# A change to a kernel

A Trainium2 kernel in raw Bass. Each change is traced through the code before it is run; then its result is given, and at the end why.

## The inputs

From the reference program:

~~~python
D_MODEL = 1024
BATCH = 1
SEQ = 256
DEPTH = 2
HEAD_DIM = 64
MIX_WIDTH = D_MODEL
MOBA_HEADS = 6
MLSTM_HEADS = 4
SWA_Q_HEADS = 6
SWA_KV_HEADS = 2
MOBA_WIDTH = MOBA_HEADS * HEAD_DIM
MLSTM_WIDTH = MLSTM_HEADS * HEAD_DIM
SWA_Q_WIDTH = SWA_Q_HEADS * HEAD_DIM
SWA_KV_WIDTH = SWA_KV_HEADS * HEAD_DIM
MOBA_BLOCK = 256
MOBA_TOPK = 3
MOBA_Q_CHUNK = 64
MLSTM_CHUNK = 64
CONV_WIDTH = 4
SWA_WINDOW = 128
ROPE_THETA = 10000.0
D_FF = 4 * D_MODEL
NORM_EPS = 1e-6
IN_SPLITS = (MOBA_WIDTH, MOBA_WIDTH, MOBA_WIDTH, SWA_Q_WIDTH, SWA_KV_WIDTH, SWA_KV_WIDTH, 2 * MLSTM_WIDTH, MLSTM_WIDTH, MLSTM_WIDTH, MLSTM_HEADS, MLSTM_HEADS)
IN_WIDTH = sum(IN_SPLITS)
GRID_W = 64
NA_HEADS = 8
NA_HEAD_DIM = 64
NA_WIN_ROWS = 8
NA_WIN_COLS = 16
NA_QCOL_BLOCK = NA_WIN_COLS
NA_KCOL_BLOCK = 2 * NA_WIN_COLS
SW_HEADS = 8
SW_KV_HEADS = 2
SW_HEAD_DIM = 64
SW_WINDOW = 128
SW_BLOCK = 128
REL_BUCKETS = 32
REL_MAX_DIST = 128
D_FF_2 = 2816
N_BRANCHES = 2
EPS = 1e-6
NEG = -1e30
def setup_inputs(seed=0):
    out = dict(first_inputs(seed))
    for name, value in second_inputs(seed + 1).items():
        if name != "x":
            out[name + "_2"] = value
    return out
def setup_inputs(seed=0):
    import zlib
    import numpy as np
    out = dict(_drawn_inputs(seed))
    spreads = {}
    factors = {'conv_b': 4.1,
     'igate_b': 8.0,
     'mlstm_norm': 4.509,
     'moba_q_norm': 8.0,
     'moba_k_norm': 8.0,
     'swa_q_norm': 8.0,
     'swa_k_norm': 8.0,
     'swa_sinks': 3.648,
     'ffn1_norm_2': 4.041,
     'mix_norm_2': 4.414,
     'b_gate_2': 8.0,
     'na_q_norm_2': 8.0,
     'na_k_norm_2': 8.0,
     'na_rpb_2': 8.0,
     'sw_q_norm_2': 8.0,
     'sw_k_norm_2': 8.0,
     'sw_sink_2': 8.0,
     't5_rel_table_2': 8.0,
     'ffn2_norm_2': 4.126}
    for name, (base, spread) in spreads.items():
        noise = np.random.default_rng([zlib.crc32(name.encode()), seed]).standard_normal(out[name].shape)
        drawn = base * np.exp(spread * noise) if base else spread * noise
        out[name] = __import__('jax').numpy.asarray(drawn.astype(out[name].dtype))
    for name, factor in factors.items():
        out[name] = (out[name] * factor).astype(out[name].dtype)
    return out
~~~

## The kernel

This version passes the check below. Parts that the changes do not touch are left out, as marked.

~~~python
from contextlib import ExitStack
import numpy as np
import concourse.bass as bass
from concourse import mybir
from concourse.alu_op_type import AluOpType as ALU
F32 = mybir.dt.float32
F32R = mybir.dt.float32r
ACT = mybir.ActivationFunctionType
X = mybir.AxisListType.X
P = 128
S = 256
T = S // P
D = 1024
DC = D // P
# ... lines 15 to 19 left out
FF1 = 4 * D
MOBA, LSTM, SWA, SWA_KV = 6, 4, 6, 2
# ... lines 22 to 33 left out
NA, SW, SW_KV = 8, 8, 2
NA_ROWS, NA_COLS = 8, 16
RPB_H, RPB_W = 2 * NA_ROWS - 1, 2 * NA_COLS - 1
WINDOW2 = 128
BUCKETS, MAX_DIST = 32, 128
FF2 = 2816
NAW, SWQW, SWKVW = NA * HD, SW * HD, SW_KV * HD
# ... lines 41 to 44 left out
ZVS = ZKS + SWKVW
ZG = ZVS + SWKVW
REL = 2 * S
# ... lines 48 to 51 left out
RAW, RING = 3, 4
PROBS = 4
TAIL = 3
AHEAD = 3
GROUP = 512
C_LN1, C_LN2, C_CONV, C_CONVB, C_IB, C_FB, C1 = 0, 8, 16, 32, 36, 37, 38
# ... lines 58 to 71 left out
OUT_ORDER = [0, 1, 2, 5, 6, 7, 3, 4]
def plan1():
    plan = []
# ... lines 75 to 81 left out
    plan = []
# ... lines 83 to 96 left out
PLAN1, PLAN2 = plan1(), plan2()
SLABS1, SLABS2 = len(PLAN1) // 2, len(PLAN2) // 2
USES1 = [len(range(s, SLABS1, RAW)) for s in range(RAW)]
USES2 = [len(range(s, SLABS2, RAW)) for s in range(RAW)]
class Book:
    def __init__(self):
        self.unit = 0
        self.made = 0
        self.fills = {}
        self.release = {}
        self.turns = 0
        self.marks = {}
    def fill(self, bank, released_by=None):
        n = self.fills[bank] = self.fills.get(bank, 0) + 1
        before = self.release.get(bank)
# ... lines 112 to 114 left out
        self.marks[name] = self.marks.get(name, 0) + n
        return self.marks[name]
def build(nc, a, out):
    ctx = ExitStack()
    with ctx:
# ... lines 120 to 126 left out
        def sem(name):
            return ctx.enter_context(nc.semaphore(name))
        x = sb("x_res", [P, T, D])
        work = sb("work", [P, 2048])
        a_hi = sb("a_hi", [P, DC, S], F32R)
        a_lo = sb("a_lo", [P, DC, S], F32R)
# ... lines 133 to 136 left out
        h_hi = sb("h_hi", [P, FF1 // P, S], F32R)
        h_lo = sb("h_lo", [P, FF1 // P, S], F32R)
# ... lines 139 to 142 left out
        ident = sb("ident", [P, P])
# ... lines 144 to 150 left out
        pcol = sb("pcol", [P, C1])
# ... lines 152 to 184 left out
        z2 = over("z2", [P, T, IN2])
# ... lines 186 to 215 left out
        acc = [ctx.enter_context(nc.psum_tensor(f"acc{i}", [P, GROUP], F32)) for i in range(4)]
        sc = [ctx.enter_context(nc.psum_tensor(f"sc{i}", [P, GROUP], F32)) for i in range(2)]
        tp = [ctx.enter_context(nc.psum_tensor(f"tp{i}", [P, GROUP], F32)) for i in range(2)]
        const_in = sem("const_in")
        x_in = sem("x_in")
        t5_dram = nc.dram_tensor("t5_by_distance", [SW, REL], F32).ap()
# ... lines 222 to 249 left out
        tp_full = [s["tp_full0"], s["tp_full1"]]
# ... lines 251 to 253 left out
        def wait(eng, what):
            if what is not None:
                eng.wait_ge(what[0], what[1])
# ... lines 257 to 259 left out
        def act_split(act, b, l, plan, slabs1, uses, to):
            while b.made < min(to, len(plan)):
                u = b.made
                name, chunks, c0, w = plan[u]
                n = len(chunks) * w
                j, slot = u // 2, (u // 2) % RAW
                if u % 2 == 0:
                    base = slabs1[slot]
                    act.wait_ge(slab_in[slot], (l * uses[slot] + base + j // RAW + 1) * 16)
                if u >= RING:
                    act.wait_ge(s["units_used"], u - RING + 1)
                nc.scalar.activation(w_hi[u % RING][:, 0:n], raw[slot][:, (u % 2) * HALF:(u % 2) * HALF + n],
                                     ACT.Copy).then_inc(s["unit_hi"], 1)
                b.made += 1
        def dve_split(dve, b, plan, to):
            while b.made < min(to, len(plan)):
                u = b.made
                name, chunks, c0, w = plan[u]
                n = len(chunks) * w
                slot = (u // 2) % RAW
                dve.wait_ge(s["unit_hi"], u + 1)
                nc.vector.tensor_tensor(w_lo[u % RING][:, 0:n], raw[slot][:, (u % 2) * HALF:(u % 2) * HALF + n],
                                        w_hi[u % RING][:, 0:n].bitcast(F32), ALU.subtract).then_inc(s["unit_lo"], 1)
                b.made += 1
                if u % 2:
                    dve.wait_ge(s["unit_lo"], u + 1)
                    dve.sem_inc(slab_free, 1)
        def products(b, plan, u, hi, lo, banks, first, last, shift, only=None):
            name, chunks, c0, w = plan[u]
            cols = min(w, GROUP)
            for i, c in enumerate(chunks):
                for t in range(T):
                    for n in range(w // cols):
# ... lines 293 to 300 left out
                        nc.tensor.matmul(o_, xh, wl, start=False, stop=False)
                        mm = nc.tensor.matmul(o_, xl, wh, start=False, stop=last and i == len(chunks) - 1)
# ... lines 303 to 309 stand in the diff
            to = [acc[i] for i in banks]
            tail = min(TAIL if len(banks) == 4 else 1, n_units)
            for n in range(n_units):
                if need is not None:
                    wait(pe, need(n))
                pe.wait_ge(s["unit_lo"], b.unit + n + 1)
                if n < n_units - tail:
                    products(b, plan, b.unit + n, hi, lo, to, n == 0, False, shift).then_inc(s["units_used"], 1)
            if tail == 1:
# ... lines 319 to 324 stand in the diff
                            mm.then_inc(s["units_used"], 1)
            b.unit += n_units
            for i in banks[:-1]:
                b.mark(f"acc_full{i}")
        def stream_done(b, banks, n_units):
            b.unit += n_units
            return [(acc_full[i], b.mark(f"acc_full{i}")) for i in banks[:-1]] + [(s["units_used"], b.unit)]
        def turn_fills(b):
            for f in range(DC // 2):
                b.turns += 1
                q = b.mark("tp") - 1
                bank = q % 2
# ... lines 337 to 371 stand in the diff
                ins = nc.scalar.activation(work[:, t * D:(t + 1) * D], x[:, t, :], ACT.Square,
# ... lines 373 to 375 left out
        def dve_norm(dve, b):
            n = b.mark("norm")
            dve.wait_ge(s["ssx_ready"], n)
            nc.vector.tensor_scalar(ms2[:, :], ss2[:, :], 1.0 / D, EPS, ALU.mult, ALU.add).then_inc(s["msx_ready"], 1)
# ... lines 380 to 382 left out
        def pool_norm(pool, b):
            n = b.mark("norm")
# ... lines 385 to 399 stand in the diff
        def layer_end(eng, name, b):
# ... lines 401 to 410 left out
        def _(sp):
# ... lines 412 to 440 left out
            with sp.Fori(0, DEPTH) as l:
                with sp.Fori(0, whole) as i:
                    for k in range(RAW):
                        src = a["slabs2"][bass.ds(l * SLABS2 + i * RAW + k, 1)].rearrange("o p n -> (o p) n")
                        sp.wait_ge(slab_free, l * SLABS2 + i * RAW + (done + k + 1 - RAW))
                        sp.dma_start(raw[k][:, :], src).then_inc(slab_in[k], 16)
                for k in range(SLABS2 - RAW * whole):
                    src = a["slabs2"][bass.ds(l * SLABS2 + (RAW * whole + k), 1)].rearrange("o p n -> (o p) n")
                    sp.wait_ge(slab_free, l * SLABS2 + (done + RAW * whole + k + 1 - RAW))
                    sp.dma_start(raw[k][:, :], src).then_inc(slab_in[k], 16)
                sp.wait_ge(slab_free, l * SLABS2 + (done + SLABS2))
                sp.sem_inc(streamed, 1)
# ... lines 453 to 467 stand in the diff
                for f in range(2):
                    bank, n, before = conv_fill(b)
                    wait(pe, before)
# ... lines 471 to 475 left out
                    mm.then_inc(tp_full[bank], 1)
# ... lines 477 to 506 left out
            def chunk_ready(n):
                if n == lstm_first:
                    pe.wait_ge(s["y_ready"], 1)
                    wait(pe, before)
                    for i in range(2):
                        for t in range(T):
                            mm = nc.tensor.transpose(tp[bank][:, i * S + t * P:i * S + (t + 1) * P],
# ... lines 514 to 529 stand in the diff
            pe_stream(pe, b, PLAN1, FF1 // P, h_hi, h_lo, range(4), released_x(b),
                      lambda n: (s["hid_lo"], n // 2 + 1) if n % 2 == 0 else None)
            b.mark("x_new", 4)
            pe.wait_ge(s["units_used"], b.unit)
# ... lines 534 to 579 left out
        HEADS1 = []
# ... lines 581 to 588 left out
        HEADS2 = []
# ... lines 590 to 653 left out
            def turn(i):
                bank, k, before = fills[i]["tp"]
                pe.wait_ge(s["prob_ready"], i + 1)
                wait(pe, before)
                blocks = 4 if full else 3
                src = prob[i % PROBS]
                for j in range(blocks):
                    frm = (j % 2) * 2 + j // 2 if full else j
                    mm = nc.tensor.transpose(tp[bank][:, j * P:(j + 1) * P], src[:, frm * P:(frm + 1) * P],
                                             ident[:, :])
                mm.then_inc(tp_full[bank], 1)
# ... lines 665 to 771 left out
        def act_heads(act, b, heads, split):
            fills = head_fills(b, heads)
            full = heads is HEADS2
            n = len(heads)
            tiles = [slice(0, S), slice(S, 2 * S)] if full else [slice(0, P), slice(P, 3 * P)]
            used = 2 * S if full else 3 * P
            probT = probT2 if full else probT1
            def exps(i):
                h, p = heads[i], i % PROBS
                if h["kind"] == "lstm":
                    act.wait_ge(s["d_seen"], h["h"] + 1)
                    for t in range(T):
                        m = gcol[:, t, 0, h["h"]:h["h"] + 1]
                        ins = nc.scalar.activation(prob[p][:, tiles[t]], prob[p][:, tiles[t]], ACT.Exp, bias=m,
                                                   scale=-1.0)
                    ins.then_inc(s["exp_done"], 1)
                    return
                soft = sum(g["kind"] != "lstm" for g in heads[:i + 1])
                act.wait_ge(s["score_seen"], soft)
                if h["sink"] is not None:
                    sk = sinks(heads)[:, h["sink"]:h["sink"] + 1]
                    nc.scalar.activation(esink[:, p, :], nmx[:, p, :], ACT.Exp, bias=sk)
                for t in range(T):
                    ins = nc.scalar.activation(prob[p][:, tiles[t]], prob[p][:, tiles[t]], ACT.Exp, scale=-1.0,
                                               bias=nmx[:, p, t:t + 1], accum_out=esum[:, p, t:t + 1])
                ins.then_inc(s["exp_done"], 1)
            def copy(i):
                bank, k, _ = fills[i]["tp"]
                act.wait_ge(tp_full[bank], k)
                nc.scalar.copy(probT[:, (i % 2) * GROUP:(i % 2) * GROUP + used], tp[bank][:, 0:used]).then_inc(s["probT_ready"], 1)
            def pair(i):
                h = heads[i]
                if h["kind"] == "lstm" or h["half"] == 0:
                    return
                bank, k, _ = fills[i]["o"]
                act.wait_ge(acc_full[bank], k)
                nc.scalar.activation(a_hi[:, h["chunk"], :], acc[bank][:, 0:S], ACT.Copy).then_inc(s["pair_hi"], 1)
            for i in range(n + 5):
                if n <= i < n + RING:
                    split(b.unit + i - n + 1)
                if i < n:
                    exps(i)
                if 3 <= i < n + 3:
                    copy(i - 3)
                if i >= 5:
                    pair(i - 5)
# ... lines 818 to 834 left out
        def act_layer1(act, l):
            b = Book()
# ... lines 837 to 846 stand in the diff
                if g == CONV_AFTER + 1:
                    for f in range(2):
                        bank, k, _ = conv_fill(b)
                        act.wait_ge(tp_full[bank], k)
# ... lines 851 to 857 stand in the diff
                for t in range(T):
                    wait(act, full[t])
                    nc.scalar.activation(z1[:, t, c0:c0 + w], acc[2 * (g % 2) + t][:, 0:w], ACT.Identity,
                                         scale=rstd[:, t:t + 1]).then_inc(s["z_act"], 1)
# ... lines 862 to 870 left out
            for f in range(5):
                bank, k, _ = heads_fill(b)
                act.wait_ge(tp_full[bank], k)
                copy_heads(hT1, kz1, f, 3, tp[bank], 2).then_inc(s["heads_t"], 1)
# ... lines 875 to 879 left out
            ins.then_inc(s["silu_conv"], 1)
# ... lines 881 to 902 stand in the diff
                if g >= 2:
                    act.wait_ge(s["act_ready"], g - 1)
                for t in range(T):
                    wait(act, full[t])
                    ins = nc.scalar.activation(act_out[g % 2][:, t, :], acc[2 * (g % 2) + t][:, 0:w], ACT.Relu,
                                               scale=rstd[:, t:t + 1])
                ins.then_inc(s["relu_out"], 1)
# ... lines 910 to 929 stand in the diff
                    gain = prow[:, 0:4 * HD].rearrange("p (y d) -> p y d", d=HD)
                    for t in range(T):
                        nc.vector.tensor_tensor(rope_gc[:, t], rope_c[:, t], gain, ALU.mult)
# ... lines 933 to 939 left out
                if g == QK_GROUP + 1:
                    dve.wait_ge(s["z_act"], 2 * (QK_GROUP + 1))
                    dve.wait_ge(s["tables_ready"], 1)
                    for h0, nh, y in TYPES1:
                        for t in range(T):
                            ins = nc.vector.tensor_tensor(by_head(qk[:, :, :])[:, t, h0:h0 + nh, :],
# ... lines 946 to 952 stand in the diff
                    tick(dve, b, dve_chain, nc.vector.tensor_reduce(ssq[:, 0:m].rearrange("p (t h) -> p t h", t=T),
                                                                    by_head(sq1[:, :, :]), X, ALU.add))
# ... lines 955 to 959 left out
            dve.wait_ge(tp_full[bank], k)
# ... lines 961 to 996 left out
            nc.vector.scalar_tensor_tensor(out=g_row[:, 1, :], in0=g_cum[:, :], scalar=-1.0, in1=g_m[:, :],
                                           op0=ALU.mult, op1=ALU.subtract).then_inc(s["gate_rows"], 1)
            for f in range(5):
                heads_fill(b)
            bank, k, _ = gcol_fill(b)
# ... lines 1002 to 1008 stand in the diff
                                                                   in1=den[:, :, :], op0=ALU.mult, op1=ALU.max))
            tick(dve, b, dve_chain, nc.vector.tensor_tensor(dabs[:, :, :], dabs[:, :, :], floor[:, :, :], ALU.max))
            tick(dve, b, dve_chain, nc.vector.reciprocal(drec[:, :, :], dabs[:, :, :]))
            dve.wait_ge(s["units_used"], b.unit)
            dve.wait_ge(acc_full[2], b.marks["acc_full2"])
            m = T * LSTM
            nc.vector.tensor_tensor(lstm_h[:, :, :].rearrange("p t (h d) -> p (t h) d", d=HD),
                                    acc[2][:, :].rearrange("p (m d) -> p m d", d=HD),
                                    drec[:, :, :].rearrange("p t h -> p (t h)").unsqueeze(2).broadcast_to([P, m, HD]),
                                    ALU.mult).then_inc(s["lstm_seen"], 1)
# ... lines 1019 to 1022 left out
            tick(dve, b, dve_chain, nc.vector.tensor_tensor(lstm_q[:, :, :], lstm_h[:, :, :], lstm_h[:, :, :], ALU.mult))
            tick(dve, b, dve_chain, nc.vector.tensor_reduce(ssq[:, 0:m].rearrange("p (t h) -> p t h", t=T),
# ... lines 1025 to 1051 stand in the diff
                nc.vector.tensor_tensor(r, r, r, ALU.mult).then_inc(s["act_ready"], 1)
                b.mark("act_ready")
# ... lines 1054 to 1061 stand in the diff
            b = Book()
            pool_norm(pool, b)
# ... lines 1064 to 1083 left out
        def pool_end(pool):
            pool.wait_ge(layer_done, 3)
            pool.sem_clear(range(min(nums), max(nums) + 1))
# ... lines 1087 to 1112 stand in the diff
                act_split(act, b, l, PLAN2, base, USES2, b.unit + n + AHEAD)
                full = stream_done(b, (0, 1), n)
# ... lines 1115 to 1119 left out
                for t in range(T):
                    wait(act, full[t])
                    ins = nc.scalar.activation(silu_out[:, t, 0:w], acc[t][:, 0:w], ACT.Silu, scale=rstd[:, t:t + 1])
                ins.then_inc(s["silu_done"], 1)
                if g:
                    act_hidden(act, b, g - 1, FG2[g - 1][1])
# ... lines 1126 to 1139 stand in the diff
                dve_split(dve, b, PLAN2, b.unit + n + AHEAD)
                stream_done(b, (0, 1), n)
                if g:
                    dve_hidden(dve, b, g - 1, FG2[g - 1][1])
                dve_split(dve, b, PLAN2, b.unit + n + AHEAD)
                full = stream_done(b, (2, 3), n)
                dve.wait_ge(s["silu_done"], b.mark("silu"))
                if g == 0:
                    dve.wait_ge(s["rstd_ready"], rn)
                for t in range(T):
                    wait(dve, full[t])
                    ins = nc.vector.scalar_tensor_tensor(out=act_out[g % 2][:, t, 0:w], in0=acc[2 + t][:, 0:w],
                                                         scalar=rstd[:, t:t + 1], in1=silu_out[:, t, 0:w],
# ... lines 1153 to 1160 stand in the diff
        def z2_released(g):
            if g < PLAIN2:
# ... lines 1163 to 1180 stand in the diff
                for f in range(7):
                    bank, n, before = heads_fill(b)
                    wait(pe, before)
                    for i, c in enumerate(TILES2[2 * f:2 * f + 2]):
                        for t in range(T):
                            mm = nc.tensor.transpose(tp[bank][:, i * S + t * P:i * S + (t + 1) * P],
# ... lines 1187 to 1202 stand in the diff
            b = Book()
# ... lines 1204 to 1216 stand in the diff
                n = len(by_columns("", D, c0, w))
                if g == HEADS_AFTER + 1:
                    for f in range(7):
                        bank, k, _ = heads_fill(b)
                        m = len(TILES2[2 * f:2 * f + 2])
                        act.wait_ge(tp_full[bank], k)
                        copy_heads(hT2, kz2, f, 4, tp[bank], m).then_inc(s["heads_t"], 1)
# ... lines 1224 to 1227 left out
                if g < PLAIN2:
                    wait(act, full[0])
                    nc.scalar.activation(z2[:, 0, c0:c0 + w], acc[2 * (g % 2)][:, 0:w], ACT.Identity,
                                         scale=rstd[:, 0:1]).then_inc(s["z_act"], 1)
                if g == PLAIN2 - 1:
                    act.wait_ge(s["z_act"], PLAIN2)
                    act.wait_ge(s["z_dve"], PLAIN2)
                    for h0, c1, m in RUNS2:
                        ins = nc.scalar.activation(sq2[:, :, h0 * HD:(h0 + m) * HD], z2[:, :, c1:c1 + m * HD],
# ... lines 1237 to 1251 stand in the diff
            layer_end(act, "act", b)
        def dve_layer2(dve, l):
            b = Book()
# ... lines 1255 to 1263 stand in the diff
            for g, (c0, w) in enumerate(IN2_GROUPS):
                n = len(by_columns("", D, c0, w))
                dve_split(dve, b, PLAN2, b.unit + n + AHEAD)
                full = stream_done(b, (2 * (g % 2), 2 * (g % 2) + 1), n)
# ... lines 1268 to 1293 left out
                if g == PLAIN2 + 1:
                    dve.wait_ge(s["rsh_ready"], 1)
                    for h0, c1, m in RUNS2:
                        zz = by_head(z2[:, :, c1:c1 + m * HD])
# ... lines 1298 to 1303 stand in the diff
                            ins = nc.vector.tensor_tensor(zz, zz, gain2[:, y:y + 1, :].broadcast_to([P, m, HD]),
                                                          ALU.mult)
                    ins.then_inc(s["normed"], 1)
            for f in range(7):
# ... lines 1308 to 1318 stand in the diff
                        c = ZG + (i // 2) * D + n * GROUP
                        to = work[:, t * D + n * GROUP:t * D + (n + 1) * GROUP] if i == 0 else act_out[0][:, t, :]
                        ins = nc.vector.tensor_tensor(to, acc[i + t][:, :], z2[:, t, c:c + GROUP], ALU.mult)
                    ins.then_inc(s[done], 1)
                dve.wait_ge(s["sw_out"], n + 1)
# ... lines 1324 to 1333 stand in the diff
            b = Book()
# ... lines 1335 to 1395 left out
    scale = np.array([-HD ** -0.5, 1, -HD ** -0.5, 1], f)
# ... lines 1397 to 1464 left out
~~~

## The check

Each version is built for the chip and then run in the instruction-level simulator with its race detector on. The run must end, and the outputs must be finite and agree with the reference within bounds. A version can fail by a data race, a semaphore race, a deadlock, NaN or inf, wrong values, a read of memory that it has not written, or a refusal by the build. The simulator fills memory that was never written with NaN and refuses most reads of bytes that still belong to an earlier tile. The race detector takes semaphore waits and drains, with what follows from them, as order. Queue order serves between TensorE's matmuls and transposes, except in the row-tile case below; on another engine it does not order a compute instruction's write after an earlier compute instruction's read, whatever the distance. It also counts as data races, when nothing orders them, two engines on one PSUM bank and 32-partition quadrant, reads included; two matmuls from different row tiles of one tiling mode into one bank and quadrant; and two Pool instructions in which different Q7 cores both read or both write the same 16 partitions, the cores being counted from each operand's start partition. A wait on an engine's compute instruction covers its earlier compute instructions. Most reads of SBUF or PSUM bytes last written under another tensor's name are refused, padding included.

## Change 1, to the kernel above

~~~diff
--- before.py
+++ after.py
@@ -303,7 +303,7 @@
                         if last and i == len(chunks) - 1 and bank != len(banks) - 1:
                             mm.then_inc(acc_full[acc.index(banks[bank])], 1)
             return mm
-        def pe_stream(pe, b, plan, n_units, hi, lo, banks, released_by, need=None, shift=0):
+        def pe_stream(pe, b, plan, n_units, hi, lo, banks, released_by, need=None, shift=0, late=None):
             for k, i in enumerate(banks):
                 _, before = b.fill(("acc", i), released_by[k])
                 wait(pe, before)
@@ -319,6 +319,8 @@
                 products(b, plan, b.unit + n, hi, lo, to, n == 0, True, shift).then_inc(s["units_used"], 1)
             else:
                 for bank in range(len(banks)):
+                    if bank == len(banks) - 1 and late is not None:
+                        late()
                     for n in range(n_units - tail, n_units):
                         mm = products(b, plan, b.unit + n, hi, lo, to, n == 0, n == n_units - 1, shift, bank)
                         if bank == len(banks) - 1:
@@ -337,35 +339,73 @@
                 n, before = b.fill(("tp", bank), (s["turn_lo"], b.turns))
                 yield f, bank, n, before, b.turns
         def pe_turn(pe, b, src, need):
-            for f, bank, n, before, k in turn_fills(b):
-                wait(pe, need(f))
-                wait(pe, before)
-                for i in range(2):
-                    for t in range(T):
+            fills = list(turn_fills(b))
+            def do(n):
+                for f, bank, _, before, k in fills[:n]:
+                    wait(pe, need(f))
+                    wait(pe, before)
+                    for i in range(2):
+                        for t in range(T):
+                            c = 2 * f + i
+                            mm = nc.tensor.transpose(tp[bank][:, i * S + t * P:i * S + (t + 1) * P],
+                                                     src(t, c), ident[:, :])
+                    mm.then_inc(tp_full[bank], 1)
+                del fills[:n]
+            return do
+        def turned(b, turn, per=2, last=None):
+            last = b.turns if last is None else last
+            def need(n):
+                c = n * per
+                if c in (2, 4):
+                    turn(1)
+                return (s["turn_lo"], last - 3 + c // 2)
+            return need
+        def act_turn(act, b, gain):
+            fills = list(turn_fills(b))
+            def do(n):
+                for f, bank, k, _, _ in fills[:n]:
+                    act.wait_ge(tp_full[bank], k)
+                    for i in range(2):
                         c = 2 * f + i
-                        mm = nc.tensor.transpose(tp[bank][:, i * S + t * P:i * S + (t + 1) * P],
-                                                 src(t, c), ident[:, :])
-                mm.then_inc(tp_full[bank], 1)
-        def turned(b):
-            return lambda n: (s["turn_lo"], b.turns - 3 + n)
-        def act_turn(act, b, gain):
-            for f, bank, n, before, k in turn_fills(b):
-                act.wait_ge(tp_full[bank], n)
-                for i in range(2):
-                    c = 2 * f + i
-                    g = 1.0 if gain is None else pcol[:, gain + c:gain + c + 1]
-                    ins = nc.scalar.activation(a_hi[:, c, :], tp[bank][:, i * S:(i + 1) * S], ACT.Identity, scale=g)
-                ins.then_inc(s["turn_hi"], 1)
+                        g = 1.0 if gain is None else pcol[:, gain + c:gain + c + 1]
+                        ins = nc.scalar.activation(a_hi[:, c, :], tp[bank][:, i * S:(i + 1) * S], ACT.Identity,
+                                                   scale=g)
+                    ins.then_inc(s["turn_hi"], 1)
+                del fills[:n]
+            return do
         def dve_turn(dve, b, gain):
-            for f, bank, n, before, k in turn_fills(b):
-                dve.wait_ge(s["turn_hi"], k)
-                for i in range(2):
-                    c = 2 * f + i
-                    g = 1.0 if gain is None else pcol[:, gain + c:gain + c + 1]
-                    ins = nc.vector.scalar_tensor_tensor(out=a_lo[:, c, :], in0=tp[bank][:, i * S:(i + 1) * S],
-                                                         scalar=g, in1=a_hi[:, c, :].bitcast(F32),
-                                                         op0=ALU.mult, op1=ALU.subtract)
-                ins.then_inc(s["turn_lo"], 1)
+            fills = list(turn_fills(b))
+            def do(n):
+                for f, bank, _, _, k in fills[:n]:
+                    dve.wait_ge(s["turn_hi"], k)
+                    for i in range(2):
+                        c = 2 * f + i
+                        g = 1.0 if gain is None else pcol[:, gain + c:gain + c + 1]
+                        ins = nc.vector.scalar_tensor_tensor(out=a_lo[:, c, :], in0=tp[bank][:, i * S:(i + 1) * S],
+                                                             scalar=g, in1=a_hi[:, c, :].bitcast(F32),
+                                                             op0=ALU.mult, op1=ALU.subtract)
+                    ins.then_inc(s["turn_lo"], 1)
+                del fills[:n]
+            return do
+        def act_next(b, split, turn):
+            split(b.unit + 1)
+            turn(2)
+            split(b.unit + 2)
+            turn(1)
+            split(b.unit + 3)
+            turn(1)
+        def dve_next(b, split, add, turn):
+            split(b.unit + 1)
+            if add is not None:
+                add(3)
+            turn(1)
+            if add is not None:
+                add(1)
+            turn(1)
+            split(b.unit + 2)
+            turn(1)
+            split(b.unit + 3)
+            turn(1)
         def act_norm(act, b, need):
             wait(act, need)
             for t in range(T):
@@ -385,15 +425,17 @@
             pool.wait_ge(s["msx_ready"], n)
             nc.gpsimd.tensor_tensor(rstd[:, :], ms2[:, :], half[:, 0:T], ALU.pow).then_inc(s["rstd_ready"], 1)
         def dve_add_x(dve, b, scale, n_units):
-            full = stream_done(b, range(4), n_units)
-            for n in range(2):
-                for t in range(T):
-                    i = n * T + t
-                    wait(dve, full[i])
+            banks = list(enumerate(stream_done(b, range(4), n_units)))
+            def do(k):
+                for i, full in banks[:k]:
+                    wait(dve, full)
+                    n, t = i // T, i % T
                     xs = x[:, t, n * GROUP:(n + 1) * GROUP]
                     nc.vector.scalar_tensor_tensor(out=xs, in0=acc[i][:, :], scalar=scale, in1=xs, op0=ALU.mult,
                                                    op1=ALU.add).then_inc(s["x_new"], 1)
                     b.mark("x_new")
+                del banks[:k]
+            return do
         def released_x(b):
             m = b.marks.get("x_new", 0)
             return [(s["x_new"], m + 1 + i) for i in range(4)]
@@ -453,15 +495,21 @@
             sp.wait_ge(x_final, 1)
             sp.dma_start(out.rearrange("o (t p) d -> p (o t) d", p=P), x[:, :, :]).then_inc(stored, 16)
             sp.wait_ge(stored, 16)
+        def x_need(b, to_come=0):
+            k = b.marks.get("x_new", 0) + to_come
+            return lambda f: (s["x_new"], k - 2 + 2 * (f // 2))
+        def x_chunk(t, c):
+            return x[:, t, c * P:(c + 1) * P]
         QK_GROUP = (QK1 * HD - 1) // GROUP
         CONV_AFTER = (ZXF + LSTM - 1) // GROUP + 1
         def pe_layer1(pe):
             b = Book()
-            pe_turn(pe, b, lambda t, c: x[:, t, c * P:(c + 1) * P], lambda f: None)
+            turn = pe_turn(pe, b, x_chunk, lambda f: None)
+            turn(2)
             for g, (c0, w) in enumerate(groups(IN1)):
                 pe_stream(pe, b, PLAN1, len(by_columns("", D, c0, w)), a_hi, a_lo,
                           [2 * (g % 2), 2 * (g % 2) + 1], [(s["z_act"], 2 * g + 1), (s["z_act"], 2 * g + 2)],
-                          turned(b) if g == 0 else None)
+                          turned(b, turn) if g == 0 else None)
                 if g != CONV_AFTER:
                     continue
                 pe.wait_ge(s["z_act"], 2 * CONV_AFTER)
@@ -514,16 +562,16 @@
                                                      lstm_h[:, t, i * P:(i + 1) * P], ident[:, :])
                     mm.then_inc(tp_full[bank], 1)
                 return (s["pair_lo"], min(n, lstm_first) + 1)
-            pe_stream(pe, b, PLAN1, DC, a_hi, a_lo, range(4), released_x(b), chunk_ready)
+            b_x = released_x(b)
+            turn = pe_turn(pe, b, x_chunk, x_need(b, 4))
+            pe_stream(pe, b, PLAN1, DC, a_hi, a_lo, range(4), b_x, chunk_ready, late=lambda: turn(1))
+            turn(1)
             b.mark("x_new", 4)
-            xn = b.marks["x_new"]
-            pe_turn(pe, b, lambda t, c: x[:, t, c * P:(c + 1) * P],
-                    lambda f: (s["x_new"], xn - 2 + 2 * (f // 2)))
             gs = groups(FF1)
             for g, (c0, w) in enumerate(gs):
                 pe_stream(pe, b, PLAN1, len(by_columns("", D, c0, w)), a_hi, a_lo,
                           [2 * (g % 2), 2 * (g % 2) + 1], [(s["relu_out"], g + 1)] * 2,
-                          turned(b) if g == 0 else None)
+                          turned(b, turn) if g == 0 else None)
                 if g:
                     pe_hidden(pe, b, g - 1, gs[g - 1][1])
             pe_hidden(pe, b, len(gs) - 1, gs[-1][1])
@@ -837,10 +885,10 @@
             act.dma_start(prow[:, 0:R1], a["prow1"][bass.ds(l, 1)].rearrange("o p n -> (o p) n")
                           .broadcast_to([P, R1])).then_inc(s["rows_in"], 16)
             zero = [0] * RAW
-            act_split(act, b, l, PLAN1, zero, USES1, 2)
+            def split(to):
+                act_split(act, b, l, PLAN1, zero, USES1, to)
             act.wait_ge(s["cols_ready"], 1)
-            act_turn(act, b, C_LN1)
-            act_split(act, b, l, PLAN1, zero, USES1, AHEAD)
+            act_next(b, split, act_turn(act, b, C_LN1))
             act_norm(act, b, None)
             for g, (c0, w) in enumerate(groups(IN1)):
                 n = len(by_columns("", D, c0, w))
@@ -851,7 +899,7 @@
                         nc.scalar.copy(xT[:, 2 * f:2 * f + 2, :], tp[bank][:, :].rearrange("p (c s) -> p c s", s=S))\
                             .then_inc(s["conv_seen"], 1)
                     gate_fill(b)
-                act_split(act, b, l, PLAN1, zero, USES1, b.unit + n + AHEAD)
+                split(b.unit + n + AHEAD)
                 full = stream_done(b, (2 * (g % 2), 2 * (g % 2) + 1), n)
                 if g == 0:
                     act.wait_ge(s["rstd_ready"], 1)
@@ -881,22 +929,21 @@
             gcol_fill(b)
             act.wait_ge(s["gcol_ready"], 1)
             nc.scalar.activation(floor[:, :, :], gcol[:, :, 1, :], ACT.Exp).then_inc(s["floor_ready"], 1)
-            act_heads(act, b, HEADS1, lambda to: act_split(act, b, l, PLAN1, zero, USES1, to))
-            act_split(act, b, l, PLAN1, zero, USES1, b.unit + OUT_ORDER.index(3) + AHEAD)
+            act_heads(act, b, HEADS1, split)
+            split(b.unit + OUT_ORDER.index(3) + AHEAD)
             bank, n, _, k = y_fill(b)
             act.wait_ge(tp_full[bank], n)
             nc.scalar.activation(a_hi[:, 3:5, :], tp[bank][:, :].rearrange("p (c s) -> p c s", s=S), ACT.Copy)\
                 .then_inc(s["pair_hi"], 1)
-            act_split(act, b, l, PLAN1, zero, USES1, b.unit + DC + AHEAD)
+            split(b.unit + DC)
             stream_done(b, range(4), DC)
             b.mark("x_new", 4)
-            act_turn(act, b, C_LN2)
+            act_next(b, split, act_turn(act, b, C_LN2))
             act_norm(act, b, (s["x_new"], b.marks["x_new"]))
-            act_split(act, b, l, PLAN1, zero, USES1, b.unit + RING)
             gs = groups(FF1)
             for g, (c0, w) in enumerate(gs):
                 n = len(by_columns("", D, c0, w))
-                act_split(act, b, l, PLAN1, zero, USES1, b.unit + n + AHEAD)
+                split(b.unit + n + AHEAD)
                 full = stream_done(b, (2 * (g % 2), 2 * (g % 2) + 1), n)
                 if g == 0:
                     act.wait_ge(s["rstd_ready"], 2)
@@ -910,20 +957,20 @@
                 if g:
                     act_hidden(act, b, g - 1, gs[g - 1][1])
             act_hidden(act, b, len(gs) - 1, gs[-1][1])
-            act_split(act, b, l, PLAN1, zero, USES1, len(PLAN1))
+            split(len(PLAN1))
             layer_end(act, "act", b)
         def dve_layer1(dve, l):
             b = Book()
             nc.vector.tensor_copy(pcol[:, 0:C1], pcol1[:, bass.ds(l, 1), :].rearrange("p o n -> p (o n)"))\
                 .then_inc(s["cols_ready"], 1)
             dve.wait_ge(s["cols_ready"], 1)
-            dve_split(dve, b, PLAN1, 2)
-            dve_turn(dve, b, C_LN1)
-            dve_split(dve, b, PLAN1, AHEAD)
+            def split(to):
+                dve_split(dve, b, PLAN1, to)
+            dve_next(b, split, None, dve_turn(dve, b, C_LN1))
             dve_norm(dve, b)
             for g, (c0, w) in enumerate(groups(IN1)):
                 n = len(by_columns("", D, c0, w))
-                dve_split(dve, b, PLAN1, b.unit + min(2, n) + AHEAD)
+                split(b.unit + min(2, n) + AHEAD)
                 if g == 1:
                     dve.wait_ge(const_in, 16 * n_const)
                     dve.wait_ge(s["rows_in"], 16)
@@ -946,7 +993,7 @@
                                                           by_head(z1[:, :, 0:QK1 * HD])[:, t, h0:h0 + nh, :],
                                                           rope_gc[:, t, y:y + 1, :].broadcast_to([P, nh, HD]), ALU.mult)
                     ins.then_inc(s["rope_a_ready"], 1)
-                dve_split(dve, b, PLAN1, b.unit + n + AHEAD)
+                split(b.unit + n + AHEAD)
                 if g == QK_GROUP + 1:
                     m = T * QK1
                     dve.wait_ge(s["sq_ready"], 1)
@@ -1002,7 +1049,7 @@
             dve.wait_ge(tp_full[bank], k)
             nc.vector.tensor_copy(gcol[:, :, :, :].rearrange("p t i h -> p (t i h)"), tp[bank][:, 0:4 * LSTM])\
                 .then_inc(s["gcol_ready"], 1)
-            dve_heads(dve, b, HEADS1, lambda to: dve_split(dve, b, PLAN1, to))
+            dve_heads(dve, b, HEADS1, split)
             dve.wait_ge(s["prob_ready"], len(HEADS1))
             dve.wait_ge(s["floor_ready"], 1)
             tick(dve, b, dve_chain, nc.vector.scalar_tensor_tensor(out=dabs[:, :, :], in0=den[:, :, :], scalar=-1.0,
@@ -1025,27 +1072,25 @@
                                                             by_head(lstm_q[:, :, :]), X, ALU.add))
             nc.vector.tensor_scalar(msq[:, 0:m], ssq[:, 0:m], 1.0 / HD, EPS, ALU.mult, ALU.add)\
                 .then_inc(s["ms_ready"], 1)
-            dve_split(dve, b, PLAN1, b.unit + RING + 2)
+            split(b.unit + RING + 2)
             dve.wait_ge(s["rsh_ready"], 2)
             hh = lstm_h[:, :, :].rearrange("p t (h d) -> p (t h) d", d=HD)
             tick(dve, b, dve_chain, nc.vector.tensor_tensor(hh, hh, rstd_h[:, 0:m].unsqueeze(2)
                                                             .broadcast_to([P, m, HD]), ALU.mult))
             g = prow[:, R_MN:R_MN + LSTM * HD].unsqueeze(1).broadcast_to([P, T, LSTM * HD])
             nc.vector.tensor_tensor(lstm_h[:, :, :], lstm_h[:, :, :], g, ALU.mult).then_inc(s["y_ready"], 1)
-            dve_split(dve, b, PLAN1, b.unit + OUT_ORDER.index(3) + AHEAD)
+            split(b.unit + OUT_ORDER.index(3) + AHEAD)
             bank, n, _, k = y_fill(b)
             dve.wait_ge(s["pair_hi"], k)
             nc.vector.tensor_tensor(a_lo[:, 3:5, :], tp[bank][:, :].rearrange("p (c s) -> p c s", s=S),
                                     a_hi[:, 3:5, :].bitcast(F32), ALU.subtract).then_inc(s["pair_lo"], 1)
-            dve_split(dve, b, PLAN1, b.unit + DC + AHEAD)
-            dve_add_x(dve, b, 1.0, DC)
-            dve_turn(dve, b, C_LN2)
+            split(b.unit + DC)
+            dve_next(b, split, dve_add_x(dve, b, 1.0, DC), dve_turn(dve, b, C_LN2))
             dve_norm(dve, b)
-            dve_split(dve, b, PLAN1, b.unit + RING)
             gs = groups(FF1)
             for g, (c0, w) in enumerate(gs):
                 n = len(by_columns("", D, c0, w))
-                dve_split(dve, b, PLAN1, b.unit + n + AHEAD)
+                split(b.unit + n + AHEAD)
                 stream_done(b, (2 * (g % 2), 2 * (g % 2) + 1), n)
                 dve.wait_ge(s["relu_out"], g + 1)
                 r = act_out[g % 2][:, :, :]
@@ -1054,8 +1099,8 @@
                 if g:
                     dve_hidden(dve, b, g - 1, gs[g - 1][1])
             dve_hidden(dve, b, len(gs) - 1, gs[-1][1])
-            dve_split(dve, b, PLAN1, len(PLAN1))
-            dve_add_x(dve, b, 1.0, FF1 // P)
+            split(len(PLAN1))
+            dve_add_x(dve, b, 1.0, FF1 // P)(4)
             dve.wait_ge(s["x_new"], b.marks["x_new"])
             layer_end(dve, "dve", b)
         def pool_layer1(pool):
@@ -1087,26 +1132,31 @@
             for e in go.values():
                 pool.sem_inc(e, 1)
         FG2 = groups(FF2)
-        def pe_ffn2(pe, b, need):
-            pe_turn(pe, b, lambda t, c: x[:, t, c * P:(c + 1) * P], need)
+        def pe_ffn2(pe, b, turn, turn_next):
             hid0 = b.marks.get("hid", 0)
             for g, (c0, w) in enumerate(FG2):
                 n = len(by_columns("", D, c0, w))
                 k = b.mark("silu")
                 pe_stream(pe, b, PLAN2, n, a_hi, a_lo, [0, 1], [(s["silu_done"], k)] * 2,
-                          turned(b) if g == 0 else None)
+                          turned(b, turn) if g == 0 else None)
                 if g:
                     pe_hidden(pe, b, g - 1, FG2[g - 1][1])
                 pe_stream(pe, b, PLAN2, n, a_hi, a_lo, [2, 3], [(s["act_ready"], k)] * 2)
             pe_hidden(pe, b, len(FG2) - 1, FG2[-1][1])
-            pe_stream(pe, b, PLAN2, FF2 // P, h_hi, h_lo, range(4), released_x(b),
-                      lambda n: (s["hid_lo"], hid0 + n // 2 + 1) if n % 2 == 0 else None)
+            b_x = released_x(b)
+            if turn_next:
+                turn = pe_turn(pe, b, x_chunk, x_need(b, 4))
+            pe_stream(pe, b, PLAN2, FF2 // P, h_hi, h_lo, range(4), b_x,
+                      lambda n: (s["hid_lo"], hid0 + n // 2 + 1) if n % 2 == 0 else None,
+                      late=(lambda: turn(2)) if turn_next else None)
             b.mark("x_new", 4)
+            return turn
         def act_ffn2(act, b, l, base, need):
             gain = b.mark("ffn") - 1
-            act_turn(act, b, 2 * DC * gain)
+            def split(to):
+                act_split(act, b, l, PLAN2, base, USES2, to)
+            act_next(b, split, act_turn(act, b, 2 * DC * gain))
             act_norm(act, b, need)
-            act_split(act, b, l, PLAN2, base, USES2, b.unit + RING)
             rn = b.marks["norm"]
             for g, (c0, w) in enumerate(FG2):
                 n = len(by_columns("", D, c0, w))
@@ -1126,14 +1176,15 @@
                 act_split(act, b, l, PLAN2, base, USES2, b.unit + n + AHEAD)
                 stream_done(b, (2, 3), n)
             act_hidden(act, b, len(FG2) - 1, FG2[-1][1])
-            act_split(act, b, l, PLAN2, base, USES2, b.unit + FF2 // P + AHEAD)
+            act_split(act, b, l, PLAN2, base, USES2, b.unit + FF2 // P)
             stream_done(b, range(4), FF2 // P)
             b.mark("x_new", 4)
-        def dve_ffn2(dve, b):
+        def dve_ffn2(dve, b, add):
             gain = b.mark("ffn") - 1
-            dve_turn(dve, b, 2 * DC * gain)
+            def split(to):
+                dve_split(dve, b, PLAN2, to)
+            dve_next(b, split, add, dve_turn(dve, b, 2 * DC * gain))
             dve_norm(dve, b)
-            dve_split(dve, b, PLAN2, b.unit + RING)
             rn = b.marks["norm"]
             for g, (c0, w) in enumerate(FG2):
                 n = len(by_columns("", D, c0, w))
@@ -1153,8 +1204,8 @@
                                                          op0=ALU.mult, op1=ALU.mult)
                 ins.then_inc(s["act_ready"], 1)
             dve_hidden(dve, b, len(FG2) - 1, FG2[-1][1])
-            dve_split(dve, b, PLAN2, b.unit + FF2 // P + AHEAD)
-            dve_add_x(dve, b, 0.5, FF2 // P)
+            dve_split(dve, b, PLAN2, b.unit + FF2 // P)
+            return dve_add_x(dve, b, 0.5, FF2 // P)
         NG2 = len(IN2_GROUPS)
         PLAIN2 = len(groups(ZG))
         Z_DVE2 = PLAIN2 + 2 * (NG2 - PLAIN2)
@@ -1163,18 +1214,16 @@
                 return [(s["z_act"], g + 1), (s["z_dve"], g + 1)]
             k = PLAIN2 + 2 * (g - PLAIN2)
             return [(s["z_dve"], k + 1), (s["z_dve"], k + 2)]
-        def x_need(b):
-            k = b.marks["x_new"]
-            return lambda f: (s["x_new"], k - 2 + 2 * (f // 2))
         TILES2 = [c + i * P for c in (ZQA, ZQS, ZKA) for i in range(4)] + [ZKS]
         HEADS_AFTER = PLAIN2 + 2
         def pe_layer2(pe):
             b = Book()
-            pe_ffn2(pe, b, lambda f: None)
-            pe_turn(pe, b, lambda t, c: x[:, t, c * P:(c + 1) * P], x_need(b))
+            turn = pe_turn(pe, b, x_chunk, lambda f: None)
+            turn(2)
+            turn = pe_ffn2(pe, b, turn, True)
             for g, (c0, w) in enumerate(IN2_GROUPS):
                 pe_stream(pe, b, PLAN2, len(by_columns("", D, c0, w)), a_hi, a_lo, [2 * (g % 2), 2 * (g % 2) + 1],
-                          z2_released(g), turned(b) if g == 0 else None)
+                          z2_released(g), turned(b, turn) if g == 0 else None)
                 if g != HEADS_AFTER:
                     continue
                 pe.wait_ge(s["normed"], 1)
@@ -1187,16 +1236,20 @@
                                                      z2[:, t, c:c + P], ident[:, :])
                     mm.then_inc(tp_full[bank], 1)
             pe_heads(pe, b, HEADS2)
+            turn = pe_turn(pe, b, lambda t, c: work[:, t * D + c * P:t * D + (c + 1) * P],
+                           lambda f: (s["merged"], f // 2 + 1))
             for n in range(2):
                 pe_stream(pe, b, PLAN2, 2, a_hi, a_lo, [0, 1], [(s["na_out"], n + 1)] * 2,
                           lambda i: (s["pair_lo"], 8) if n == 0 and i == 0 else None)
+                if n == 1:
+                    turn(2)
                 pe_stream(pe, b, PLAN2, 2, a_hi, a_lo, [2, 3], [(s["sw_out"], n + 1)] * 2, None, NAW // P)
-            pe_turn(pe, b, lambda t, c: work[:, t * D + c * P:t * D + (c + 1) * P],
-                    lambda f: (s["merged"], f // 2 + 1))
-            pe_stream(pe, b, PLAN2, DC, a_hi, a_lo, range(4), released_x(b),
-                      lambda n: (s["turn_lo"], b.turns - 3 + n // 2))
+            b_x = released_x(b)
+            next_turn = pe_turn(pe, b, x_chunk, x_need(b, 4))
+            pe_stream(pe, b, PLAN2, DC, a_hi, a_lo, range(4), b_x, turned(b, turn, 1, b.turns - 4),
+                      late=lambda: next_turn(2))
             b.mark("x_new", 4)
-            pe_ffn2(pe, b, x_need(b))
+            pe_ffn2(pe, b, next_turn, False)
             pe.wait_ge(s["units_used"], b.unit)
             layer_end(pe, "pe", b)
         def act_layer2(act, l):
@@ -1204,13 +1257,14 @@
             base = [DEPTH * u for u in USES1]
             act.dma_start(prow[:, 0:R2], a["prow2"][bass.ds(l, 1)].rearrange("o p n -> (o p) n")
                           .broadcast_to([P, R2])).then_inc(s["rows_in"], 16)
-            act_split(act, b, l, PLAN2, base, USES2, 2)
+            def split(to):
+                act_split(act, b, l, PLAN2, base, USES2, to)
             act.wait_ge(s["cols_ready"], 1)
             act_ffn2(act, b, l, base, None)
+            act_next(b, split, act_turn(act, b, DC))
             act.wait_ge(s["x_new"], b.marks["x_new"])
             act.dma_start(na_bias[:, :, :, :], na_skew[bass.ds(l, 1)].rearrange("o p t h k -> (o p) t h k"))\
                 .then_inc(s["bias_in"], 16)
-            act_turn(act, b, DC)
             act_norm(act, b, (s["x_new"], b.marks["x_new"]))
             rn = b.marks["norm"]
             for g, (c0, w) in enumerate(IN2_GROUPS):
@@ -1237,15 +1291,16 @@
                                                    ACT.Square)
                     ins.then_inc(s["sq_ready"], 1)
             act.wait_ge(s["z_dve"], Z_DVE2)
-            zg = z2[:, :, ZG:ZG + 2 * D]
-            nc.scalar.activation(zg, zg, ACT.Sigmoid).then_inc(s["g_ready"], 1)
-            act_heads(act, b, HEADS2, lambda to: act_split(act, b, l, PLAN2, base, USES2, to))
-            act_split(act, b, l, PLAN2, base, USES2, b.unit + 8 + AHEAD)
+            act_heads(act, b, HEADS2, split)
+            zg = z2[:, :, ZG:ZG + 2 * D].rearrange("p t (i n c) -> p t i n c", i=2, n=2)
+            for n in range(2):
+                nc.scalar.activation(zg[:, :, :, n, :], zg[:, :, :, n, :], ACT.Sigmoid).then_inc(s["g_ready"], 1)
+            split(b.unit + 8 + 1)
             for n in range(2):
                 stream_done(b, (0, 1), 2)
                 stream_done(b, (2, 3), 2)
-            act_turn(act, b, None)
-            act_split(act, b, l, PLAN2, base, USES2, b.unit + DC + AHEAD)
+            act_next(b, split, act_turn(act, b, None))
+            split(b.unit + DC)
             stream_done(b, range(4), DC)
             b.mark("x_new", 4)
             act_ffn2(act, b, l, base, (s["x_new"], b.marks["x_new"]))
@@ -1255,9 +1310,10 @@
             nc.vector.tensor_copy(pcol[:, 0:C2], pcol2[:, bass.ds(l, 1), :].rearrange("p o n -> p (o n)"))\
                 .then_inc(s["cols_ready"], 1)
             dve.wait_ge(s["cols_ready"], 1)
-            dve_split(dve, b, PLAN2, 2)
-            dve_ffn2(dve, b)
-            dve_turn(dve, b, DC)
+            def split(to):
+                dve_split(dve, b, PLAN2, to)
+            add = dve_ffn2(dve, b, None)
+            dve_next(b, split, add, dve_turn(dve, b, DC))
             dve_norm(dve, b)
             rn = b.marks["norm"]
             nh = 2 * NA + SW + SW_KV
@@ -1298,6 +1354,7 @@
                         r = rstd_h[:, 0:T * nh].rearrange("p (t h) -> p t h", t=T)[:, :, h0:h0 + m]
                         ins = nc.vector.tensor_tensor(zz, zz, r.unsqueeze(3).broadcast_to([P, T, m, HD]), ALU.mult)
                     tick(dve, b, dve_chain, ins)
+                if g == PLAIN2 + 2:
                     for y, (c1, m) in enumerate(TYPES2):
                         for t in range(T):
                             zz = by_head(z2[:, :, c1:c1 + m * HD])[:, t]
@@ -1308,11 +1365,15 @@
                 heads_fill(b)
             dve.wait_ge(t5_in, 16)
             dve.wait_ge(s["bias_ready"], 1)
-            dve_heads(dve, b, HEADS2, lambda to: dve_split(dve, b, PLAN2, to))
-            dve.wait_ge(s["g_ready"], 1)
+            dve_heads(dve, b, HEADS2, split)
+            turn = dve_turn(dve, b, None)
             for n in range(2):
                 for i, done in ((0, "na_out"), (2, "sw_out")):
-                    dve_split(dve, b, PLAN2, b.unit + 2 + AHEAD)
+                    split(b.unit + 2 + (AHEAD if n == 0 else 1))
+                    if i == 0:
+                        dve.wait_ge(s["g_ready"], n + 1)
+                    elif n == 1:
+                        turn(2)
                     full = stream_done(b, (i, i + 1), 2)
                     for t in range(T):
                         wait(dve, full[t])
@@ -1324,10 +1385,12 @@
                 both = work[:, :].rearrange("p (t d) -> p t d", t=T)[:, :, n * GROUP:(n + 1) * GROUP]
                 nc.vector.tensor_tensor(both, both, act_out[0][:, :, :], ALU.add).then_inc(s["merged"], 1)
                 dve.wait_ge(s["merged"], n + 1)
-            dve_turn(dve, b, None)
-            dve_split(dve, b, PLAN2, b.unit + DC + AHEAD)
-            dve_add_x(dve, b, 1.0, DC)
-            dve_ffn2(dve, b)
+            split(b.unit + 2)
+            turn(1)
+            split(b.unit + 3)
+            turn(1)
+            split(b.unit + DC)
+            dve_ffn2(dve, b, dve_add_x(dve, b, 1.0, DC))(4)
             dve.wait_ge(s["x_new"], b.marks["x_new"])
             layer_end(dve, "dve", b)
         def pool_layer2(pool):
~~~

### Trace

**Step 1. Hunks in order.**
- `pe_stream`: a `late` callback runs before the last bank's tail loop.
- `pe_turn`, `act_turn`, `dve_turn`: these become closures handing out n fills of `tp[0..1]`. `turned` emits fills when c is 2 or 4. `act_next` and `dve_next` interleave weight splits, residual adds and turns (`turn_hi`, `turn_lo`, `a_hi`, `a_lo`).
- `dve_add_x`: closure over `acc0..3`, `x`, `x_new`. `x_need` gains `to_come`; `x_chunk` is new.
- Layer 1 PE/ACT/DVE: one turn goes inside the output projection's last bank, and splits stop at `b.unit + DC`.
- `ffn2`: PE's takes a turn in and hands a turn out, DVE's takes an add in and hands an add out; ACT's changes to `act_next`, and its split before the down stream stops at `b.unit + FF2 // P`.
- Layer 2: gates come in two halves (`g_ready` 1, 2), the gain moves to `g == PLAIN2 + 2`, the merge turn starts between streams, and its last two fills move into the DC stream.

**Step 2. Layer 1 opening.** PE emits f=0,1, then needs `turn_lo` 1 and `unit_lo` 1. DVE runs split 1, f0, f1, split 2, f2, split 3, f3. At n=1, c=2, so PE emits f=2 and waits `turn_lo` 2 and `unit_lo` 2. At n=2, c=4, so f=3 is emitted before the wait on `unit_lo` 3. DVE makes unit 3 after f2, and ACT makes it after its own f2. At n=3 PE needs `unit_lo` 4, and f=3 is already out, so ACT and DVE get through f3 to the group loop. This closes.

**Step 3. Does the late turn in layer 1 overwrite `a_hi` while the last bank still reads it?** Tail units are 5, 6, 7, which `OUT_ORDER` maps to chunks 7, 3, 4. `late=lambda: turn(1)` turns f=0 only, writing chunks 0 and 1. Their readers, units 0 and 1, precede the transposes on PE, and ACT waits on `tp_full`. The f=1 fill writes chunks 2 and 3 and is issued by `turn(1)` after the stream. No overlap.

**Step 4. Can PE hang inside `late`?** It waits `x_new` ≥ k-2, that is, the adds from `acc0` and `acc1`. Both are signalled before bank 3 starts. DVE first does `split(b.unit + 1)`, with `b.unit` already advanced by the argument `dve_add_x`. With O the old base, that unit is u = O+8, for which ACT waits `units_used` ≥ O+5. The first phase finishes units 0..4, giving exactly O+5. `add(3)` needs `acc_full2`, also signalled. The fourth add writes columns 512 up, while f=0,1 read below 512. The order holds.

**Step 5. ffn2 to the next turn.** FF2//P = 22 units with tail 3 leave `units_used` at O+19, and u = O+22 needs O+19. The stream reads `h_hi` and `h_lo`, so turning f=0,1 into `a_hi` chunks 0..3 touches no operand of it. The following IN2 group has four units with per=2, as in step 2.

**Step 6. Gates and gain.** The Sigmoid runs on `[p, t, i, c]` half n, and DVE reads `ZG + (i // 2) * D + n * GROUP` after `g_ready` n+1. These are the same columns. `normed` at `PLAIN2 + 2` precedes PE's wait after `HEADS_AFTER`, and the rstd multiply in the group before ended in `tick`. Both are ordered.

**Step 7. Merge turn, first half.** Let U be `b.unit` after the heads in layer 2. The streams use U..U+7. ACT does `split(b.unit + 8 + 1)`, up to U+9; u = U+8 needs `units_used` U+5, given by the first unit of the n=1 `na` stream. PE emits `turn(2)` after that stream. ACT then writes chunks 0..3, while the n=1 `sw` stream reads from shift NAW//P = 4 up. DVE does split U+9, then `turn(2)`. This part progresses.

**Step 8. Merge turn, second half: is each unit made before PE needs it?** The base is now U+8 on all engines. ACT runs `act_next`: split U+9 (nothing new), f0 and f1, split U+10, f2, split U+11, f3, and only then `split(b.unit + DC)`. DVE runs `split(b.unit + 2)` = U+10, f2, `split(b.unit + 3)` = U+11, f3, then `split(b.unit + DC)`.

PE runs the DC stream with `turned(b, turn, 1, b.turns - 4)`, so c = n:
- n=0: `turn_lo` last-3, `unit_lo` U+9. Met.
- n=1: `turn_lo` last-3, `unit_lo` U+10. Met.
- n=2: c=2, emits f=2; `turn_lo` last-2, `unit_lo` U+11. ACT and DVE pass f2 and make U+11. Met.
- n=3: c=3, no turn; `turn_lo` last-2, then `pe.wait_ge(s["unit_lo"], b.unit + n + 1)` = U+12.
- n=4: c=4 would emit f=3.

**Step 9. Does anything make unit U+12 earlier?** `unit_lo` U+12 needs `unit_hi` U+12 from ACT. ACT's earlier limits are U+3 from the last IN2 group, U+RING = U+4 from `act_heads`, U+9, U+10 and U+11. The next split sits behind `turn(1)` for f=3, which waits on `tp_full` from PE's n=4. DVE is likewise inside f3, waiting `turn_hi`. PE at n=3 waits `unit_lo` U+12. The cycle is PE n=3 → DVE split U+16 → DVE f3 → ACT f3 → PE n=4. With per=2 the last fill came at n=2, before the fourth unit; with per=1 it comes after the fourth unit's wait. Three splits ahead are one short.

**Step 10. Remaining places.** `next_turn(2)` in the DC tail writes chunks 0..3 while the tail reads 5, 6, 7, which is disjoint. The second `ffn2` hands no turn on, and its first group fills with per=2, as in step 2. The tp releases stay in `turn_lo` order, since fills are listed in the same order on PE, ACT and DVE.

**Step 11. Weighing.** No unordered access appeared in the printed lines before the layer 2 merge. The wait cycle of steps 8 and 9 depends on no timing: it is met on every schedule in the first pass through layer 2. The forecast is that the run stops there with PE, ACT and DVE waiting on each other.

Verdict before the run: it deadlocks (chance of passing: 4 in 100).

### Result

The version deadlocked.

~~~text
DeadlockException: Deadlock detected!
simulate(): machine quiescent with 36 timeline(s) still parked — deadlock:
  core 0 I-4053: parked on SemWait { wait: SyncWait { sync_type: semaphore, id: 124, ant_name: Some("unit_lo"), wait_mode: sem_ge_imm, wait_value: Some(112), wait_reg: None }, receive_overhead_ns: 29 }
  core 0 I-6422: parked on SemWait { wait: SyncWait { sync_type: semaphore, id: 127, ant_name: Some("tp_full1"), wait_mode: sem_ge_imm, wait_value: Some(23), wait_reg: None }, receive_overhead_ns: 8 }
~~~

## Trying a fix

Step 9 found it. `unit_lo` 112 is U+12, so U = 100; `tp_full1` 23 is likely ACT waiting for f=3. With `per=1`, `c in (2, 4)` in `turned` emits that fill one unit late. PE must emit it before unit n=3's wait; one line supplies that.

~~~diff
--- before.py
+++ after.py
@@ -357,5 +357,5 @@
             def need(n):
                 c = n * per
-                if c in (2, 4):
+                if n in (2 // per, 2 // per + 1):
                     turn(1)
                 return (s["turn_lo"], last - 3 + c // 2)
~~~

With per=1 the fills now go out at n=2 and n=3, each before that unit's weight wait; with per=2 they stay at n=1 and n=2. The f=3 fill needs `merged` 2 and the earlier `tp[1]` release, both already reachable, and writes chunks 6 and 7, whose last readers precede it on PE. ACT and DVE then reach `split(b.unit + DC)`. What remains is a race in unprinted lines or after the old stopping point. Chance of passing: 86 in 100.

The patched version passed the check.

The run confirms that the deadlock is gone and that no hidden fault showed in the simulator; it was not run on a chip. The patch cures the fault: only the merge's f=3 fill moves, one unit earlier, and `per=2` calls keep n=1 and n=2. Nothing of the change is given up. "so U = 100" rests on step 9's match, since the plan's lines are left out, and no hunk was tested alone. ACT and DVE could instead split to `b.unit + 4` before their last `turn(1)`.

## Why change 1 failed

The rule comes from the code's own semaphore waits: a fill must be issued before any wait whose producer stands behind that fill on another engine. In the earlier kernel `pe_turn` issued all four fills before this stream, so no weight wait of the stream stood before a fill. The Trainium skill's page on debugging hangs lists unsatisfiable waits as a cause, so a chip would hang too (not run).

The trace in hindsight. The forecast was right. Steps 8 and 9 decided it, and both hold when recounted. That 112 equals U+12 cannot be recounted from the printed lines, since the plan's lines are left out. Step 5's "four units" rests on `by_columns`, and step 10's tail chunks "5, 6, 7" on the order in `plan2`, both left out; step 6 leans on the body of `tick`, also left out. Step 9's limit "U+3 from the last IN2 group" rests on ACT's split in that loop, which is left out too; the message, with `unit_lo` still short of 112, bears out that the unit was not made earlier. The patched version keeps the early turns, the split gates and the late callbacks, which settles those doubts for the simulator only.

To carry over. When fills are moved into the loop that consumes them, run the trigger for every stride it is called with, and check that each fill is issued before the first wait whose producer stands behind that fill on another engine.
